# A change to a kernel

A Trainium2 kernel in raw Bass. Each change is traced through the code before it is run; then its result is given, and at the end why.

## The inputs

From the reference program:

~~~python
D_MODEL = 1024
BATCH = 1
SEQ = 128
DEPTH = 1
DEC_BATCH = 1
DEC_SEQ = 512
PAST_LEN = 128
GRID_W = 64
N_HEADS = 8
N_KV_HEADS = 2
GROUP = N_HEADS // N_KV_HEADS
HEAD_DIM = 64
ATTN_WIDTH = N_HEADS * HEAD_DIM
KV_WIDTH = N_KV_HEADS * HEAD_DIM
WINDOW = 128
BLOCK = 128
ROPE_THETA = 10000.0
AXIS_DIM = HEAD_DIM // 2
AXIS_FREQS = AXIS_DIM // 2
CONV_CH = D_MODEL - ATTN_WIDTH
CONV_K = 31
CONV_PAD = CONV_K // 2
IN_WIDTH = ATTN_WIDTH + 2 * KV_WIDTH + 2 * CONV_CH
MIX_WIDTH = ATTN_WIDTH + CONV_CH
N_KEYS = 128
N_EXPERTS = N_KEYS * N_KEYS
PEER_HEADS = 8
PEER_QDIM = 256
PEER_HALF = PEER_QDIM // 2
PEER_TOPK = 16
PEER_TOKEN_BLOCK = 128
EPS = 1e-6
kernel_name = "hybrid_dit_swa_conformer_peer_step"
_drawn_inputs = setup_inputs
def setup_inputs(seed: int = 0) -> dict:
    key = jax.random.key(seed)
    ks = jax.random.split(key, 24)
    f = jnp.float32
    n = lambda k, shape, s: jax.random.normal(k, shape, f) * s
    return {
        "x_prompt": n(ks[0], (BATCH, SEQ, D_MODEL), 1.0),
        "x_sample": n(ks[1], (DEC_BATCH, DEC_SEQ, D_MODEL), 1.0),
        "cache_k": n(ks[2], (DEC_BATCH, DEPTH, PAST_LEN, N_KV_HEADS, HEAD_DIM), 1.0),
        "cache_v": n(ks[3], (DEC_BATCH, DEPTH, PAST_LEN, N_KV_HEADS, HEAD_DIM), 1.0),
        "c": n(ks[4], (DEC_BATCH, D_MODEL), 1.0),
        "c_ctx": n(ks[5], (D_MODEL,), 1.0),
        "norm1": 1.0 + n(ks[6], (DEPTH, D_MODEL), 0.01),
        "norm2": 1.0 + n(ks[7], (DEPTH, D_MODEL), 0.01),
        "w_ada": n(ks[8], (DEPTH, D_MODEL, 6 * D_MODEL), 0.5 * D_MODEL ** -0.5),
        "b_ada": n(ks[9], (DEPTH, 6 * D_MODEL), 0.02),
        "w_in": n(ks[10], (DEPTH, D_MODEL, IN_WIDTH), D_MODEL ** -0.5),
        "w_out": n(ks[11], (DEPTH, MIX_WIDTH, D_MODEL), MIX_WIDTH ** -0.5),
        "q_norm": 1.0 + n(ks[12], (DEPTH, HEAD_DIM), 0.01),
        "k_norm": 1.0 + n(ks[13], (DEPTH, HEAD_DIM), 0.01),
        "attn_sink": n(ks[14], (DEPTH, N_HEADS), 0.5),
        "conv_dw": n(ks[15], (DEPTH, CONV_K, CONV_CH), CONV_K ** -0.5),
        "conv_dw_b": n(ks[16], (DEPTH, CONV_CH), 0.02),
        "conv_ln_g": 1.0 + n(ks[17], (DEPTH, CONV_CH), 0.01),
        "conv_ln_b": n(ks[18], (DEPTH, CONV_CH), 0.02),
        "conv_pw": n(ks[19], (DEPTH, CONV_CH, CONV_CH), CONV_CH ** -0.5),
        "peer_wq": n(ks[20], (DEPTH, D_MODEL, PEER_HEADS * PEER_QDIM), D_MODEL ** -0.5),
        "peer_keys": n(ks[21], (DEPTH, PEER_HEADS, 2, N_KEYS, PEER_HALF), PEER_HALF ** -0.5),
        "peer_u": n(ks[22], (DEPTH, N_EXPERTS, D_MODEL), D_MODEL ** -0.5),
        "peer_v": n(ks[23], (DEPTH, N_EXPERTS, D_MODEL), 1.0),
    }
def setup_inputs(seed=0):
    import zlib
    import numpy as np
    out = dict(_drawn_inputs(seed))
    spreads = {}
    factors = {'cache_k': 3.197,
     'cache_v': 11.356,
     'norm1': 5.718,
     'norm2': 11.131,
     'q_norm': 8.0,
     'k_norm': 5.518,
     'attn_sink': 8.0,
     'conv_dw_b': 4.348,
     'conv_ln_g': 36.58,
     'conv_ln_b': 17.754}
    for name, (base, spread) in spreads.items():
        noise = np.random.default_rng([zlib.crc32(name.encode()), seed]).standard_normal(out[name].shape)
        drawn = base * np.exp(spread * noise) if base else spread * noise
        out[name] = __import__('jax').numpy.asarray(drawn.astype(out[name].dtype))
    for name, factor in factors.items():
        out[name] = (out[name] * factor).astype(out[name].dtype)
    return out
~~~

## The kernel

This version passes the check below. Parts that the changes do not touch are left out, as marked.

~~~python
from contextlib import ExitStack
import concourse.bass as bass
from concourse import mybir
F32 = mybir.dt.float32
F32R = mybir.dt.float32r
BF16 = mybir.dt.bfloat16
U32 = mybir.dt.uint32
ACT = mybir.ActivationFunctionType
ALU = mybir.AluOpType
AX_X = mybir.AxisListType.X
P = 128
D = 1024
DC = D // P
T_L, T_P = 512, 128
N = T_L + T_P
TILES = N // P
TP = TILES - 1
ORDER = (4, 3, 2, 1, 0)
N_GATHER = 2
N_DENSE = TILES - N_GATHER
ND = N_DENSE * P
HEADS, KV, HD = 8, 2, 64
QC = HEADS * HD // P
QK = QC + 1
CC = 4
TAPS, PAD = 31, 15
NY = T_L + PAD + T_P
YP = T_L + PAD
PH = 8
SB = 2 * PH
TOP = 16
SLOTS = PH * TOP
KEYS = 128
EPS = 1e-6
SCALE = HD ** -0.5
MASKED = -1e30
RUNS = [(0, 1, 16), (1, 1, 8), (2, 1, 5), (3, 1, 4), (4, 1, 3), (5, 3, 2), (8, 8, 1)]
CAND = sum(n * w for _, n, w in RUNS)
RING = 4
N_ADA1, N_IN, N_ADA2, N_PW, N_OUT, N_WQ, N_ADA3 = 16, 14, 24, 4, 8, 16, 8
S_ADA1, S_IN, S_PW, S_OUT, S_WQ, S_ADA3, S_END = 0, 16, 54, 58, 66, 82, 90
ADA_G = 4
N_MID = N_ADA2 // ADA_G
ADA_H = ADA_G // 2
N_HALF = N_ADA2 // ADA_H
IN_KINDS = [("a", 0), ("g", 0), ("a", 1), ("g", 1), ("k", 0), ("a", 2), ("g", 2), ("q", 1), ("q", 2), ("a", 3), ("g", 3), ("q", 3), ("q", 4), ("v", 0)]
QK_BLOCK = [b for b, (kind, _) in enumerate(IN_KINDS) if kind in "kq"]
SUM_AFTER = {0: 5, 1: 8, 2: 9}
SPREAD_IN = {6: 0, 9: 1, 10: 2}
TURN_IN = {7: 0, 10: 1, 11: 2}
def in_block(b):
    return S_IN + b + ADA_H * min(b, N_HALF)
def half_block(i):
    return in_block(i) + 1
V_NORM1, V_NORM2, V_BADA, V_COND, V_QG, V_KG, V_CW, V_CB, V_LG, V_LB, V_SINK = 0, 8, 16, 64, 80, 81, 82, 206, 210, 214, 218
V_END = V_SINK + HEADS
C_ID, C_SEL, C_ROT, C_MASK, C_IOTA, C_SUM, C_COS, C_SIN, C_END = 0, 128, 130, 258, 898, 1026, 1028, 1540, 2052
COLS = 32
M_SH1, M_SC1, M_G1, M_SH2, M_SC2, M_G2 = (8 * i for i in range(6))
GSTEPS = SLOTS // 16
NUMBER_STEPS = 2 + len(RUNS)
HEAD_STEPS = 2 * 5 * TILES + len(RUNS) + 5 * TILES + 2
GR = 4
GB = 16
JB = 8
STEPS = KEYS // JB
TG = 32
NG = ND // TG
QUAD = 4
# ... lines 70 to 82 left out
UNITS = attention_units()
N_UNITS = len(UNITS)
SQ_UNIT = 6
TAP_OPS = TAPS + 1
def build(nc, x_in, wblk, vecs, consts, kctx, vctx, keys, table, ublk, vtab, y_out, o_k, o_v):
    ctx = ExitStack()
    with ctx:
        def sb(name, shape, dt=F32):
            return ctx.enter_context(nc.sbuf_tensor(name, shape, dt))
        def sem(name):
            return ctx.enter_context(nc.semaphore(name))
        x = sb("x", [P, DC, N])
        vec = sb("vec", [P, V_END])
        con = sb("con", [P, C_END])
# ... lines 97 to 116 left out
        def view(c0, *shape):
            n = 1
            for k in shape:
                n *= k
            flat = slab[:, c0:c0 + n]
            names = "abcd"[:len(shape)]
            if len(shape) == 1:
                return flat
            return flat.rearrange(f"p ({' '.join(names)}) -> p {' '.join(names)}", **dict(zip(names, shape)))
# ... lines 126 to 130 left out
        GLW = PAD + T_L + PAD + T_P + PAD
# ... lines 132 to 150 left out
        scr = view(25344, 2, TILES, P)
        hit = view(13824, TILES, CAND, TOP)
        place = view(22784, TILES * TOP * CAND // 2).bitcast(BF16).rearrange("p (t n k) -> p t n k", t=TILES, n=CAND)
        cand, cand2, eid = view(17824, TILES, CAND), view(18080, TILES, CAND), view(35456, TILES, CAND)
        hit_last = view(35712, N_GATHER, CAND, TOP)
        half, half_last = view(22784, TILES, TOP, CAND // 2), view(37312, N_GATHER, TOP, CAND // 2)
        ex = view(18608, TILES, PH, TOP)
        count = view(19248, CAND * TOP // 2).bitcast(BF16).rearrange("p (n k) -> p n k", n=CAND)
        accs = (view(9216, 2, D), view(23552, 2, D))
        e1u, e2u = (view(33792 + n, ND).bitcast(U32) for n in (0, ND))
        gnT, away = view(34560, ND), view(34944, 4, KEYS)
        hot_a, hot_b = view(15360, 4, 4, P), view(17408, 4, 4, P)
        gbuf = view(19456, 2, KEYS, TG)
        uraw, vraw = view(5120, 2, 2, DC, P), view(19456, 2, 2, D)
        rows = view(11264, GR, 2 * D)
        gin = view(33792, 2, NG, QUAD * TG)
        wgt = view(36864, 4, ND)
        slab_at = nc.lookup_mloc(slab).addr
        def split(name, c0, shape):
            return nc.alloc_sbuf_tensor_at(name, shape, F32R, offset=slab_at + 4 * c0)
        whi, uhi, vhi = split("whi", 0, [P, 2, ND]), split("uhi", 768, [P, 2, DC, P]), split("vhi", 3072, [P, 2, D])
        ulo, vlo, wlo = split("ulo", 5120, [P, 4, DC, P]), split("vlo", 19456, [P, 4, D]), split("wlo", 36864, [P, 4, ND])
        hhi, hlo = split("hhi", 27648, [P, DC, ND]), split("hlo", 30720, [P, DC, ND])
        g_dram = nc.dram_tensor("g_dram", [KEYS // QUAD, P, NG, QUAD * TG], F32).ap()
        psum = ctx.enter_context(nc.psum_tensor("psum", [P, 8, 512], F32))
        def bank(b, n=1):
            return psum[:, b:b + n, :].rearrange("p a n -> p (a n)")
# ... lines 178 to 181 left out
        znorm = sem("znorm"); rd_set = sem("rd_set"); root_summed = sem("root_summed"); root_inverse = sem("root_inverse"); rooted = sem("rooted"); rot_done = sem("rot_done"); rot_read = sem("rot_read"); qk_ready = sem("qk_ready"); sc_done = sem("sc_done")
        sc_read = sem("sc_read"); mx_ready = sem("mx_ready"); ex_done = sem("ex_done"); p_ready = sem("p_ready"); tp_done = sem("tp_done")
        tp_read = sem("tp_read"); pv_done = sem("pv_done"); attn_ready = sem("attn_ready"); conv_step = sem("conv_step")
        centred = sem("centred"); yscaled = sem("yscaled"); y_ready = sem("y_ready"); sk_done = sem("sk_done"); sk_read = sem("sk_read")
        shifted = sem("shifted"); exped = sem("exped"); picked = sem("picked"); found = sem("found"); looked = sem("looked")
        ranked = sem("ranked"); folded = sem("folded"); number_step = sem("number_step"); valued = sem("valued"); h2_tp = sem("h2_tp")
        h2_tok = sem("h2_tok"); dve_step = sem("dve_step"); topk_step = sem("topk_step"); paced = sem("paced")
        paced_pool = sem("paced_pool"); by_slot = sem("by_slot"); slot_number = sem("slot_number"); slot_set = sem("slot_set"); tried = sem("tried"); dense_looked = sem("dense_looked"); halves_set = sem("halves_set")
        hot_a_set = sem("hot_a_set"); hot_b_set = sem("hot_b_set"); hot_c_set = sem("hot_c_set"); away_set = sem("away_set")
        g_made = sem("g_made"); g_first = sem("g_first"); g_laid = sem("g_laid"); hsplit = sem("hsplit"); uhi_set = sem("uhi_set"); ulo_set = sem("ulo_set")
        vhi_set = sem("vhi_set"); vlo_set = sem("vlo_set"); act_done = sem("act_done"); gel_set = sem("gel_set"); w_set = sem("w_set")
        whi_set = sem("whi_set"); wlo_set = sem("wlo_set"); out_done = sem("out_done"); row_used = sem("row_used")
        ix_copied = sem("ix_copied"); dots = sem("dots"); gelued = sem("gelued"); coef = sem("coef"); acc_set = sem("acc_set")
        summed = sem("summed"); evacuated = sem("evacuated"); fin_tp = sem("fin_tp"); fin_read = sem("fin_read"); stored = sem("stored")
        kv_stored = sem("kv_stored")
        lead_in = [sem(f"lead_in{i}") for i in range(N_ADA1)]
        ring_in = [sem(f"ring_in{i}") for i in range(RING)]
        u_in, v_in, g_in, g_out = ([sem(f"{n}{i}") for i in range(2)] for n in ("u_in", "v_in", "g_in", "g_out"))
        row_in = [sem(f"row_in{i}") for i in range(GR)]
        block = ctx.enter_context(nc.Block())
        def V(col, n=1):
            return vec[:, col:col + n]
        ident = con[:, C_ID:C_ID + P]
        lin, stat = (bank(0, 2), bank(2, 2)), bank(4, 2)
        def g_group(b):
            per = P // TG
            return ORDER[N_GATHER + b // per] * per + b % per
        def token_of(b):
            return g_group(b * 4 // TG) * TG + b * 4 % TG
        def hot_a_split(b):
            return 1 if b % 4 == 3 else 2
        def final_src(k):
            return accs[k][:, 0, :] if k < N_GATHER else rows[:, k - N_GATHER, 0:D]
        @block.sync
        def _(sp):
            def load(blk, n):
                def one(j, i=None):
                    at = blk + j
                    src = wblk[at] if i is None else wblk[bass.ds(i * RING + at, 1)].rearrange("a p c n -> (a p) c n")
                    sp.wait_ge(blk_done, at - RING + 1 if i is None else i * RING + (at - RING + 1))
                    sp.dma_start(ring[:, at % RING], src).then_inc(ring_in[at % RING], 16)
                whole = n // RING
                with sp.Fori(0, whole) as i:
                    for j in range(RING):
                        one(j, i)
                for j in range(whole * RING, n):
                    one(j)
            sp.dma_start(vec[:], vecs).then_inc(ld_vec, 16)
            sp.dma_start(lead[0], wblk[0]).then_inc(lead_in[0], 16)
            sp.dma_start(x[:], x_in).then_inc(ld_x, 16)
            sp.dma_start(con[:, 0:C_ROT], consts[:, 0:C_ROT]).then_inc(ld_sel, 16)
            for j in range(1, N_ADA1):
                sp.dma_start(lead[j], wblk[j]).then_inc(lead_in[j], 16)
# ... lines 235 to 243 left out
            def u_pair(b, r):
                sp.dma_start(uraw[:, b].rearrange("p two c n -> p (two c n)"), ublk[r].rearrange("a p n -> (a p) n")).then_inc(u_in[b], 16)
            def v_pair(b, r):
                sp.dma_start(vraw[:, b].rearrange("p two n -> p (two n)"), vv[r].rearrange("a i n -> (a i) n")).then_inc(v_in[b], 16)
            def weights_quad(b, r):
                sp.dma_start(gin[:, b].rearrange("p g m -> p (g m)"), g_dram[r].rearrange("a i g m -> (a i) (g m)")).then_inc(g_in[b], 16)
            def load_quad(q_, odd, last=False):
                sp.wait_ge(act_done, 4 * q_ - 2)
                u_pair(0, bass.ds(2 * q_, 1))
                sp.wait_ge(out_done, 4 * q_ - 2)
                v_pair(0, bass.ds(2 * q_, 1))
                sp.wait_ge(act_done, 4 * q_)
                u_pair(1, bass.ds(2 * q_ + 1, 1))
                if not last:
                    sp.wait_ge(w_set, 4 * q_)
                    weights_quad(1 - odd, bass.ds(q_ + 1, 1))
                sp.wait_ge(out_done, 4 * q_)
                v_pair(1, bass.ds(2 * q_ + 1, 1))
            def group_out(b, q0, q1, done):
                sp.dma_start(g_dram[q0:q1, :, g_group(b), :].rearrange("q i m -> i q m"),
                             gbuf[:, b % 2].rearrange("p k t -> p (k t)").rearrange("p (q m) -> p q m", m=QUAD * TG)[:, q0:q1, :]).then_inc(done, 16)
            quads = KEYS // QUAD
            sp.wait_ge(blk_done, S_END)
            for b in range(2):
                u_pair(b, slice(b, b + 1))
            for b in range(NG - 1):
                sp.wait_ge(g_laid, 8 * (b + 1))
                group_out(b, 0, quads, g_out[b % 2])
            sp.wait_ge(g_laid, ND // 4)
            group_out(NG - 1, 0, 2, g_first)
            sp.wait_ge(g_out[0], 16 * (NG // 2))
            v_pair(0, slice(0, 1))
            sp.wait_ge(g_out[1], 16 * (NG // 2 - 1))
            sp.wait_ge(g_first, 16)
            for b in range(2):
                weights_quad(b, slice(b, b + 1))
            group_out(NG - 1, 2, quads, g_out[1])
            v_pair(1, slice(1, 2))
            sp.wait_ge(g_out[1], 16 * (NG // 2))
            with sp.Fori(0, (quads - 2) // 2) as i:
                load_quad(2 * i + 1, 1)
                load_quad(2 * i + 2, 0)
            load_quad(quads - 1, 1, True)
            for k in range(TILES):
                t = ORDER[k]
                sp.wait_ge(fin_read, DC * (k + 1))
# ... lines 290 to 292 left out
        def _(pe):
            def weights(seq, i=None):
                if seq < N_ADA1:
                    pe.wait_ge(lead_in[seq], 16)
                    return lead[seq]
                n = 16 * ((seq - N_ADA1) // RING + 1)
                pe.wait_ge(ring_in[seq % RING], n if i is None else i * 16 + n)
                return ring[:, seq % RING]
            def ada(seq, b, j0=0, j1=ADA_G):
                for j in range(j0, j1):
                    w = weights(seq + j - j0)
                    for c in range(DC):
                        at = COLS * (c % 4)
                        last = pe.matmul(psum[at:at + COLS, b, j * P:(j + 1) * P], scond[:, c, :], w[:, c, :], start=(c < 4), stop=(c >= DC - 4))
                    last.then_inc(blk_done, 1)
            def ada_turn(rows_, b, g):
                for j in range(ADA_G):
                    col = 2 * (ADA_G * g + j)
                    last = pe.matmul(psum[:, b, col:col + 2], rows_[:, j * P:(j + 1) * P], con[:, C_SEL:C_SEL + 2], start=True, stop=True)
                return last
            def both(dst, w, src, l0, p0, start, stop):
                pe.matmul(dst[:, 0:512], w, src[:, l0:l0 + T_L], start=start, stop=stop)
                return pe.matmul(dst[:, 512:N], w, src[:, p0:p0 + T_P], start=start, stop=stop)
            def column_sum(src, chunks, k):
                if k:
                    pe.wait_ge(sums_read, k)
                for c in range(chunks):
                    last = both(stat, ones[:], src[:, c, :], 0, T_L, c == 0, c == chunks - 1)
                last.then_inc(sums, 1)
            def linear(dst, w, src, chunks=DC, p0=T_L, fresh=None):
                for c in range(chunks):
                    if fresh is not None:
                        pe.wait_ge(h_ready, fresh + c + 1)
                    last = both(dst, w[:, c, :], src[:, c, :], 0, p0, c == 0, c == chunks - 1)
                last.then_inc(blk_done, 1)
# ... lines 328 to 341 left out
            def root_sums(c):
                pe.wait_ge(lin_act, QK_BLOCK[c] + 1)
                if c:
                    pe.wait_ge(znorm, c)
                else:
                    pe.wait_ge(ld_con, 48)
                    pe.wait_ge(sums_read, 1)
                for t in range(TILES):
                    at = 2 * P + KV * (TILES * c + t)
                    last = pe.matmul(psum[:, 5, at:at + KV], zsq[:, c % 2, t * P:(t + 1) * P], con[:, C_SUM:C_SUM + KV], start=True, stop=True)
                last.then_inc(root_summed, 1)
            def spread_root(c):
                pe.wait_ge(rooted, c + 1)
                if c:
                    pe.wait_ge(znorm, c)
                for t in range(TILES):
                    last = pe.matmul(stat[:, t * P:(t + 1) * P], roots[:, c % 2, t * P:(t + 1) * P], ident, start=True, stop=True)
                last.then_inc(spread, 1)
            def rotate(c, turns):
                pe.wait_ge(znorm, c + 1)
                pe.wait_ge(mod_set, 1 + turns)
                if c:
                    pe.wait_ge(rot_read, c)
                pe.matmul(psum[:, 6, :], con[:, C_ROT:C_ROT + P], z[:, c, 0:T_L], start=True, stop=True).then_inc(rot_done, 1)
            for b, (kind, _) in enumerate(IN_KINDS):
                g = b // 2
# ... lines 368 to 428 left out
            def turned(un):
                nk = UNITS[un][4]
                pe.wait_ge(rd_set, un + 1)
                for j in range(4):
                    k = 4 * un + j
                    if k >= 2:
                        pe.wait_ge(tp_read, k - 1)
                    for b in range(nk):
                        last = pe.matmul(psum[:, 2 * (k % 2), b * P:(b + 1) * P], sm[un % 3][:, j, b * P:(b + 1) * P], diag[:, un % 2, j, :],
                                         start=True, stop=True)
                    last.then_inc(tp_done, 1)
# ... lines 440 to 454 left out
            def conv_sum(src, b, chunks):
                for c in range(chunks):
                    pe.matmul(psum[:, b, :], ones[:], src[:, c, 0:512], start=(c == 0), stop=(c == chunks - 1))
                    last = pe.matmul(psum[:, b + 1, 0:NY - 512], ones[:], src[:, c, 512:NY], start=(c == 0), stop=(c == chunks - 1))
                last.then_inc(sums, 1)
# ... lines 460 to 490 left out
            def out_blocks(i, first):
                for j in range(RING):
                    pe.wait_ge(lin_dve, max(j - 1, 0) + 1 if first else i * RING + j)
                    linear(lin[j % 2], weights(S_OUT + j, None if first else i), mix)
# ... lines 495 to 516 left out
            def query_blocks(i, first):
                for j in range(RING):
                    pe.wait_ge(lin_act, N_IN + N_PW + max(j - 1, 0) if first else i * RING + (N_IN + N_PW + j - 1))
                    linear(lin[j % 2], weights(S_WQ + j, None if first else i), h, fresh=DC if first and j == 0 else None)
                    if first and j < 2:
                        key_scores(j)
                    elif not first or j > 2:
                        key_scores(j - 1, None if first else i)
# ... lines 525 to 569 left out
            def activations(n, jj):
                b = jj % 2
                pe.wait_ge(uhi_set, n + 1)
                pe.wait_ge(ulo_set, n + 1)
                pe.wait_ge(gel_set, n - 1)
                m_ = 0
                for c in range(DC):
                    for w, m in ((uhi[:, b], hhi), (uhi[:, b], hlo), (ulo[:, jj % 4], hhi)):
                        last = pe.matmul(psum[:, b, 0:ND], w[:, c, :], m[:, c, :], start=(m_ == 0), stop=(m_ == 3 * DC - 1))
                        m_ += 1
                last.then_inc(act_done, 1)
            def outputs(n, jj, start, stop):
                b, r = jj % 2, jj % 4
                for s_ in (whi_set, wlo_set, vhi_set, vlo_set):
                    pe.wait_ge(s_, n + 1)
                for t in range(N_DENSE):
                    part = slice(t * P, (t + 1) * P)
                    for half in range(2):
                        cols = slice(512 * half, 512 * (half + 1))
                        for k, (w, m) in enumerate(((whi[:, b], vhi[:, b]), (whi[:, b], vlo[:, r]), (wlo[:, r], vhi[:, b]))):
                            last = pe.matmul(psum[:, 2 + 2 * t + half, :], w[:, part], m[:, cols], start=start and k == 0, stop=stop and k == 2)
                last.then_inc(out_done, 1)
            pe.wait_ge(g_laid, ND // 4)
            for jj in range(JB):
                if jj >= 2:
# ... lines 595 to 614 left out
        def _(act):
            def add_shift(half, col):
                for c in range(DC):
                    act.wait_ge(scaled, DC * half + c + 1)
                    act.activation(h[:, c, 0:T_L], h[:, c, 0:T_L], ACT.Identity, bias=mod[:, col + c, 0:1])
                    act.activation(h[:, c, T_L:N], h[:, c, T_L:N], ACT.Identity, bias=mod[:, col + c, 1:2]).then_inc(h_ready, 1)
# ... lines 621 to 624 left out
            act.activation(h, x[:], ACT.Square).then_inc(squares, 1)
            def copy_rows(done, dst, b):
                act.wait_ge(blk_done, done)
                act.copy(dst, psum[:, b, :]).then_inc(row_copied, 1)
            groups1 = N_ADA1 // ADA_G
            for g in range(groups1):
# ... lines 631 to 635 left out
            for b, (kind, c) in enumerate(IN_KINDS):
                act.wait_ge(blk_done, in_block(b) + 1)
                src = lin[b % 2][:, 0:N]
                if kind == "v":
                    act.copy(vtok.rearrange("p t n -> p (t n)"), src).then_inc(lin_act, 1)
                elif kind in "kq":
                    act.copy(z[:, c, :], src)
# ... lines 643 to 665 left out
            def exps(un):
                b, nk = un % 3, UNITS[un][4]
                act.wait_ge(mx_ready, un + 1)
                for j in range(4):
                    act.activation(sm[b][:, j, 0:nk * P], sm[b][:, j, 0:nk * P], ACT.Exp, bias=nm[:, b, j:j + 1], accum_out=rs[:, b, j:j + 1])
                act.activation(es[:, b, :], sd[:, b, :], ACT.Exp).then_inc(ex_done, 1)
            def lay(un):
                nk = UNITS[un][4]
                if un >= 2:
                    act.wait_ge(pv_done, un - 1)
                for j in range(4):
                    k, at = 4 * un + j, 2 * (j % 2) + j // 2
                    act.wait_ge(tp_done, k + 1)
                    act.copy(pt[:, un % 2, 0:nk, at, :], psum[:, 2 * (k % 2), 0:nk * P].rearrange("p (k n) -> p k n", k=nk)).then_inc(tp_read, 1)
            def mixed(un):
                t, pair, _, _, _ = UNITS[un]
                act.wait_ge(pv_done, un + 1)
                act.copy(mix[:, 2 * pair:2 * pair + 2, t * P:(t + 1) * P],
                         psum[:, 1 + 2 * (un % 2), 0:2 * P].rearrange("p (h n) -> p h n", h=2)).then_inc(attn_ready, 1)
# ... lines 685 to 700 left out
            for b in range(N_PW):
                act.wait_ge(blk_done, S_PW + b + 1)
                act.copy(mix[:, QC + b, :], lin[b % 2][:, 0:N]).then_inc(lin_act, 1)
            with act.Fori(0, N_OUT) as i:
                act.wait_ge(lin_dve, i + 2)
# ... lines 706 to 710 left out
            act.wait_ge(h_ready, 2 * DC)
            act.copy(hhi[:], h[:, :, 0:ND]).then_inc(hsplit, 1)
            def queries(i, first):
                for j in range(RING):
                    act.wait_ge(blk_done, S_WQ + j + 1 if first else i * RING + (S_WQ + j + 1))
                    if not first:
                        act.wait_ge(sk_done, i * RING + (j + 1 - RING))
                    act.copy(q[:, j, :], lin[j % 2][:, 0:N]).then_inc(lin_act, 1)
            queries(0, True)
            with act.Fori(1, N_WQ // RING) as i:
                queries(i, False)
            for k in range(N_GATHER):
                for half in range(2):
                    act.wait_ge(h2_tp, 2 * k + half + 1)
                    act.copy(h2tok[:, k, 512 * half:512 * (half + 1)], psum[:, 2 * k + half, :]).then_inc(h2_tok, 1)
            for g in range(N_ADA3 // ADA_G):
                copy_rows(S_ADA3 + ADA_G * (g + 1), modrow[2][:, g], 4 + g)
            def u_lead(n, jj, first=False):
                act.wait_ge(u_in[jj // 2 % 2], n * 4 - 4 * (jj % 4) + 16)
                if not (first and jj < 2):
                    act.wait_ge(act_done, n - 1)
                act.copy(uhi[:, jj % 2], uraw[:, jj // 2 % 2, jj % 2]).then_inc(uhi_set, 1)
            act.wait_ge(shifted, 1)
            act.activation(ex, ex, ACT.Exp).then_inc(exped, 1)
            act.wait_ge(hsplit, 2)
            for n in range(2):
                u_lead(n, n, True)
            for k in range(N_DENSE):
                t = ORDER[N_GATHER + k]
                act.wait_ge(by_slot, k + 1)
                act.copy(eT[:, t * P:(t + 1) * P], psum[:, k, 0:P]).then_inc(slot_number, 1)
                act.copy(gT[:, t * P:(t + 1) * P], psum[:, k, P:2 * P])
                act.activation(gnT[:, t * P:(t + 1) * P], psum[:, k, P:2 * P], ACT.Copy, scale=-1.0).then_inc(slot_set, 1)
            def distance(b):
                if b % (P // 4) == 0:
                    act.wait_ge(halves_set, b * 4 // P + 1)
                col = token_of(b) + 3
                act.activation(away[:, b % 4, :], con[:, C_IOTA:C_IOTA + KEYS], ACT.Abs, bias=e2T[:, col:col + 1], scale=-1.0).then_inc(away_set, 1)
            def hot_row(b):
                col = token_of(b) + 3
                act.wait_ge(away_set, b + 1)
                if b >= 4:
                    act.wait_ge(g_made, b - 3)
                act.activation(hot_b[:, b % 4, 3, :], away[:, b % 4, :], ACT.Relu, bias=gT[:, col:col + 1], scale=gnT[:, col:col + 1])\
                    .then_inc(hot_c_set, 1)
            act.wait_ge(slot_set, N_DENSE)
            for b in range(3):
                distance(b)
            for b in range(2):
                hot_row(b)
            for b in range(ND // 4):
                if b + 3 < ND // 4:
                    distance(b + 3)
                if b + 2 < ND // 4:
                    hot_row(b + 2)
                group, m = divmod(b, TG // 4)
                act.wait_ge(g_made, b + 1)
                if m == 0 and group >= 2:
                    act.wait_ge(g_out[group % 2], 16 * (group // 2))
                act.copy(gbuf[:, group % 2, :, 4 * m:4 * m + 4],
                         psum[:, 4 + b % 4, :].rearrange("p (t k) -> p k t", t=4)).then_inc(g_laid, 1)
            gwf = gw[:].rearrange("p t s -> p (t s)")
            def v_lead(n, jj, first=False):
                act.wait_ge(v_in[jj // 2 % 2], n * 4 - 4 * (jj % 4) + 16)
                if not (first and jj < 2):
                    act.wait_ge(out_done, n - 1)
                act.copy(vhi[:, jj % 2, :], vraw[:, jj // 2 % 2, jj % 2, :]).then_inc(vhi_set, 1)
            def gelu(n, jj):
                act.wait_ge(act_done, n + 1)
                act.activation(wgt[:, jj % 4, :], psum[:, jj % 2, 0:ND], ACT.Gelu).then_inc(gel_set, 1)
            def w_lead(n, jj):
                act.wait_ge(w_set, n + 1)
                act.copy(whi[:, jj % 2, :], wgt[:, jj % 4, :]).then_inc(whi_set, 1)
            def coefficients(n, jj, static=False):
                for e in range(2):
                    at = 2 * (jj % JB) + e
                    act.wait_ge(dots, 2 * n + (e + 1))
                    act.activation(ge[:, at:at + 1], av[:, at:at + 1], ACT.Gelu).then_inc(gelued, 1)
                    act.wait_ge(gelued, 2 * n + (e + 1))
                    g_col = slice(2 * n + e, 2 * n + e + 1) if static else bass.ds(2 * n + e, 1)
                    act.activation(cf[:, at:at + 1], gwf[:, g_col], ACT.Copy, scale=ge[:, at:at + 1]).then_inc(coef, 1)
# ... lines 792 to 816 left out
            for t in range(N_DENSE):
                k = N_GATHER + t
                act.wait_ge(out_done, KEYS)
                act.wait_ge(summed, N_GATHER)
                act.copy(final_src(k), bank(2 + 2 * ORDER[k], 2)).then_inc(evacuated, 1)
        @block.vector
        def _(v):
            steps = [0]
            def step(ins):
                steps[0] += 1
                return ins.then_inc(dve_step, 1)
            def settle():
                v.wait_ge(dve_step, steps[0])
            def read_mod(k, b, n, col):
                v.wait_ge(ada_tp, k)
                bias = V(V_BADA + col, n).unsqueeze(2).broadcast_to([P, n, 2])
                v.tensor_tensor(mod[:, col:col + n, :], psum[:, b, 0:2 * n].rearrange("p (c k) -> p c k", k=2), bias, ALU.add).then_inc(mod_set, 1)
                v.wait_ge(mod_set, k)
            def norm_gain(half, scale_col, norm_col):
                for k in range(2):
                    step(v.scalar_tensor_tensor(out=gain[:, half, k, :], in0=mod[:, scale_col:scale_col + DC, k], scalar=1.0,
                                                in1=V(norm_col, DC), op0=ALU.add, op1=ALU.mult))
                settle()
            def inverse_mean(k, r, src, width):
                v.wait_ge(sums, k)
                v.tensor_scalar(r, src, 1.0 / width, EPS, ALU.mult, ALU.add).then_inc(sums_read, 1)
                v.wait_ge(sums_read, k)
                v.reciprocal(r, r).then_inc(inverse, 1)
            def rms_scale(half, root_k):
                v.wait_ge(root, root_k)
                for c in range(DC):
                    v.scalar_tensor_tensor(out=h[:, c, 0:T_L], in0=x[:, c, 0:T_L], scalar=gain[:, half, 0, c:c + 1], in1=rb[:, 0:T_L],
                                           op0=ALU.mult, op1=ALU.mult)
                    v.scalar_tensor_tensor(out=h[:, c, T_L:N], in0=x[:, c, T_L:N], scalar=gain[:, half, 1, c:c + 1], in1=rb[:, T_L:N],
                                           op0=ALU.mult, op1=ALU.mult).then_inc(scaled, 1)
# ... lines 852 to 867 left out
            def gate(c, ready):
                v.wait_ge(lin_act, ready)
                step(v.tensor_tensor(gl[:, c, PAD:PAD + T_L], ga[:, c], gg[:, c], ALU.mult))
                step(v.tensor_tensor(gl[:, c, 2 * PAD + T_L:GLW - PAD], gap[:, c], ggp[:, c], ALU.mult))
                settle()
# ... lines 873 to 882 left out
            def inverse_root(c):
                v.wait_ge(root_summed, c + 1)
                at = 2 * P + KV * TILES * c
                step(v.tensor_scalar(rr[:, c, :], psum[:, 5, at:at + KV * TILES], 1.0 / HD, EPS, ALU.mult, ALU.add))
                settle()
                v.reciprocal(rr[:, c, :], rr[:, c, :]).then_inc(root_inverse, 1)
            def unit_root(c):
                v.wait_ge(spread, c + 1)
                v.scalar_tensor_tensor(out=z[:, c, :], in0=z[:, c, :], scalar=V(V_QG if c else V_KG), in1=stat[:, 0:N],
                                       op0=ALU.mult, op1=ALU.mult).then_inc(znorm, 1)
                v.wait_ge(znorm, c + 1)
                if c >= 2:
                    v.wait_ge(qk_ready, c - 1)
                step(v.tensor_tensor(rope[:, c % 2, 0, :], z[:, c, 0:T_L], con[:, C_COS:C_COS + T_L], ALU.mult))
            def place_turn(c):
                v.wait_ge(rot_done, c + 1)
                v.tensor_tensor(rope[:, c % 2, 1, :], psum[:, 6, :], con[:, C_SIN:C_SIN + T_L], ALU.mult).then_inc(rot_read, 1)
                settle()
                v.wait_ge(rot_read, c + 1)
                v.tensor_tensor(z[:, c, 0:T_L], rope[:, c % 2, 0, :], rope[:, c % 2, 1, :], ALU.add).then_inc(qk_ready, 1)
# ... lines 903 to 948 left out
            def reciprocals(un):
                b = un % 3
                v.wait_ge(ex_done, un + 1)
                step(v.tensor_tensor(rd[:, b, :], rs[:, b, :], es[:, b, :], ALU.add))
                settle()
                step(v.reciprocal(rd[:, b, :], rd[:, b, :]))
                settle()
                if un >= 2:
                    v.wait_ge(tp_done, 4 * (un - 1))
                v.tensor_tensor(diag[:, un % 2], ident.unsqueeze(1).broadcast_to([P, 4, P]), rd[:, b, :].unsqueeze(2).broadcast_to([P, 4, P]), ALU.mult)\
                    .then_inc(rd_set, 1)
# ... lines 960 to 964 left out
            for un in range(N_UNITS):
# ... lines 966 to 969 left out
                if un < 2:
                    v.wait_ge(sums_read, 2)
                    v.wait_ge(conv_step, CC * TAP_OPS)
                    for c in range(2 * un, 2 * un + 2):
                        v.tensor_tensor(y[:, c, :], y[:, c, :], rb, ALU.subtract).then_inc(centred, 1)
                if un == SQ_UNIT - 3:
                    v.wait_ge(centred, CC)
# ... lines 977 to 1005 left out
            v.wait_ge(scaled, 2 * DC)
            v.wait_ge(hsplit, 1)
            v.tensor_tensor(hlo[:], h[:, :, 0:ND], hhi[:].bitcast(F32), ALU.subtract).then_inc(hsplit, 1)
            def hold():
                v.sem_inc(paced, 1)
            def numbers(i):
                v.wait_ge(folded, i * TILES)
                v.tensor_reduce(ef[:, :, bass.ds((i - 1) * TOP, TOP)], half, AX_X, ALU.add).then_inc(looked, 1)
            def search(i, first):
                k = [0]
                def tk(ins):
                    k[0] += 1
                    return ins.then_inc(topk_step, 1)
                def own():
                    v.wait_ge(topk_step, i * HEAD_STEPS + (1 + k[0]))
                    hold()
                for s_ in range(2):
                    def sc(t):
                        return psum[:, 4 + 2 * s_ + t // 4, (t % 4) * P:(t % 4 + 1) * P]
# ... lines 1025 to 1074 left out
                assert k[0] == HEAD_STEPS
            v.tensor_copy(count, con[:, C_IOTA:C_IOTA + CAND].unsqueeze(2).broadcast_to([P, CAND, TOP])).then_inc(topk_step, 1)
            search(0, True)
            with v.Fori(1, PH) as i:
# ... lines 1079 to 1081 left out
            def tried_numbers(k):
                t = N_GATHER + k
                v.tensor_tensor(hit[:, t], place[:, t], eid[:, t, :].unsqueeze(2).broadcast_to([P, CAND, TOP]), ALU.mult).then_inc(tried, 1)
            def dense_numbers(k):
                t = N_GATHER + k
                v.wait_ge(tried, k + 1)
                v.tensor_reduce(ef[:, t, (PH - 1) * TOP:PH * TOP], hit[:, t].rearrange("p n k -> p k n"), AX_X, ALU.add).then_inc(dense_looked, 1)
            def u_rest(n, jj):
                v.wait_ge(uhi_set, n + 1)
                v.tensor_tensor(ulo[:, jj % 4], uraw[:, jj // 2 % 2, jj % 2], uhi[:, jj % 2].bitcast(F32), ALU.subtract).then_inc(ulo_set, 1)
            exh = ex.rearrange("p t h k -> p (t h) k")
            v.wait_ge(found, PH)
# ... lines 1094 to 1109 left out
            for k in range(N_DENSE):
# ... lines 1111 to 1121 left out
                for b in range(k * P // 4, (k + 1) * P // 4):
                    if b >= 4:
                        v.wait_ge(g_made, b - 3)
                    for m in range(3):
                        col = token_of(b) + m
# ... lines 1127 to 1132 left out
                if k == 0:
                    v.wait_ge(folded, TILES * (PH - 1) + N_GATHER)
                    v.tensor_reduce(ef[:, 0:N_GATHER, (PH - 1) * TOP:PH * TOP], half_last, AX_X, ALU.add)\
                        .then_inc(looked, 1)
                    v.wait_ge(looked, PH)
                    step(v.tensor_copy(idxu[:, 0:N_GATHER], ef[:, 0:N_GATHER]))
                    settle()
                    for n in range(2):
                        u_rest(n, n)
            v.wait_ge(acc_set, 1)
            v.wait_ge(h2_tok, 2 * N_GATHER)
            def w_rest(n, jj):
                v.wait_ge(whi_set, n + 1)
                v.wait_ge(w_set, n + 1)
                v.tensor_tensor(wlo[:, jj % 4, :], wgt[:, jj % 4, :], whi[:, jj % 2, :].bitcast(F32), ALU.subtract).then_inc(wlo_set, 1)
            def v_rest(n, jj):
                v.wait_ge(vhi_set, n + 1)
                v.tensor_tensor(vlo[:, jj % 4, :], vraw[:, jj // 2 % 2, jj % 2, :], vhi[:, jj % 2, :].bitcast(F32), ALU.subtract).then_inc(vlo_set, 1)
            def weigh(n, jj):
                v.wait_ge(gel_set, n + 1)
                v.wait_ge(g_in[jj // QUAD], 2 * n - 2 * jj + 16)
                m = jj % QUAD
                wb = wgt[:, jj % 4, :].rearrange("p (g t) -> p g t", t=TG)
                v.tensor_tensor(wb, wb, gin[:, jj // QUAD, :, m * TG:(m + 1) * TG], ALU.mult).then_inc(w_set, 1)
            def dot(n, jj, k, e):
                sl = 2 * jj + e
                v.wait_ge(row_in[sl % GR], 8 * n - 8 * (jj % (GR // 2)) + 16)
                v.scalar_tensor_tensor(out=rows[:, sl % GR, 0:D], in0=rows[:, sl % GR, 0:D], scalar=1.0, in1=h2tok[:, k, :],
                                       op0=ALU.mult, op1=ALU.mult, accum_out=av[:, sl:sl + 1]).then_inc(dots, 1)
            def add_row(n, jj, k, e, first=False):
                sl = 2 * jj + e
                v.wait_ge(coef, 2 * n + (e + 1))
                if not first:
                    v.wait_ge(row_used, 2 * n + e)
                v.scalar_tensor_tensor(out=accs[k][:, e, :], in0=rows[:, sl % GR, D:2 * D], scalar=cf[:, sl:sl + 1], in1=accs[k][:, e, :],
                                       op0=ALU.mult, op1=ALU.add).then_inc(row_used, 1)
            def expert_step(i, k, first=False, last=False):
                for jj in range(JB):
                    n = i * JB + jj
                    v_rest(n, jj)
                    if not (last and jj == JB - 1 or first and jj == 0):
                        u_rest(n + 1, (jj + 1) % JB)
                    weigh(n, jj)
                    dot(n, jj, k, 0)
                    w_rest(n, jj)
                    dot(n, jj, k, 1)
                    for e in range(2):
                        add_row(n, jj, k, e, first and jj == 0 and e == 0)
            expert_step(0, 0, True)
            for k in range(N_GATHER):
                if k == 1:
                    v.wait_ge(acc_set, 2)
                    expert_step(GSTEPS, 1)
                with v.Fori(k * GSTEPS + 1, (k + 1) * GSTEPS - k) as i:
# ... lines 1187 to 1189 left out
            for k in range(N_GATHER):
                v.tensor_tensor(accs[k][:, 0, :], accs[k][:, 0, :], accs[k][:, 1, :], ALU.add).then_inc(summed, 1)
            for k in range(TILES):
                t = ORDER[k]
# ... lines 1194 to 1200 left out
        def _(pool):
            pool.memset(scond[:], 0.0).then_inc(cond_zero, 1)
            pool.memset(ones[:], 1.0).then_inc(ones_set, 1)
            def look_up(i, tiles, hit, half):
# ... lines 1205 to 1208 left out
                pool.sem_inc(paced_pool, 1)
                pool.tensor_scalar(bestf[:, :, 0, :], bestf[:, :, 0, :], float(KEYS), None, ALU.mult).then_inc(number_step, 1)
                pool.wait_ge(number_step, i * NUMBER_STEPS + 2)
                at = 0
# ... lines 1213 to 1227 left out
            idxf = idxu[:].rearrange("p t s -> p (t s)")
            def fetch_pair(n, jj, copies, static=False, wait=True):
                q_ = jj % JB
                half = q_ // 4
                if q_ % 4 == 0:
                    pool.tensor_copy(ixr[:, half, :], idxf[:, 2 * n:2 * n + 8] if static else idxf[:, bass.ds(2 * n, 8)]).then_inc(ix_copied, 1)
                    pool.wait_ge(ix_copied, copies)
                for e in range(2):
                    sl = 2 * q_ + e
                    if wait:
                        pool.wait_ge(row_used, 2 * n + (e + 1 - GR))
                    pool.sem_inc(paced_pool, 1)
                    pool.indirect_dma_start(out=rows[:, sl % GR, :], out_offset=None, in_=table,
                                            in_offset=bass.IndirectOffsetOnAxis(ap=ixr[:, half, sl % 8:sl % 8 + 1], axis=0)).then_inc(row_in[sl % GR], 16)
            pool.wait_ge(row_copied, (N_ADA1 + N_ADA2 + N_ADA3) // ADA_G)
            pool.wait_ge(ada_tp, 2 + N_MID)
            pool.wait_ge(hsplit, 2)
            pool.wait_ge(h2_tok, 2 * N_GATHER)
            pool.memset(accs[0], 0.0).then_inc(acc_set, 1)
            for k in range(N_DENSE):
                pool.wait_ge(halves_set, k + 1)
                if k == N_DENSE - 1:
                    fetch_pair(0, 0, 1, True, False)
                for b in range(k * P // 4, (k + 1) * P // 4):
                    if b >= 4:
                        pool.wait_ge(g_made, b - 3)
                    col = token_of(b)
                    for m in range(hot_a_split(b)):
                        last = pool.tensor_scalar(hot_a[:, b % 4, m, :], con[:, C_IOTA:C_IOTA + KEYS], e1T[:, col + m:col + m + 1], None, ALU.is_equal)
                    last.then_inc(hot_a_set, 1)
            pool.wait_ge(g_made, ND // 4)
            fetch_pair(1, 1, 1, True, False)
            pool.wait_ge(g_out[1], 16 * (NG // 2))
            pool.memset(accs[1], 0.0).then_inc(acc_set, 1)
            for n in range(2, JB + 1):
                fetch_pair(n, n, n // 4 + 1, True)
            with pool.Fori(1, STEPS - 1) as i:
                for jj in range(JB):
                    fetch_pair(i * JB + (jj + 1), jj + 1, i * 2 + ((jj + 1) // 4 + 1))
            for jj in range(JB - 1):
                n = KEYS - JB + jj + 1
                fetch_pair(n, jj + 1, n // 4 + 1, True)
    return nc
def constants():
    import numpy as np
    con = np.zeros((P, C_END), np.float32)
    con[:, C_ID:C_ID + P] = np.eye(P)
    for j in range(0, P, COLS):
        con[j, C_SEL] = con[j + 1, C_SEL + 1] = 1.0
# ... lines 1277 to 1298 left out
def kernel(x_prompt, x_sample, cache_k, cache_v, c, c_ctx, norm1, norm2, w_ada, b_ada, w_in, w_out, q_norm, k_norm, attn_sink,
# ... lines 1300 to 1303 left out
    def by_feature(x):
        x = np.asarray(x)
        return np.ascontiguousarray(x.reshape(x.shape[0], -1, P).transpose(2, 1, 0))
    def blocks(w):
        w = np.asarray(w)
        w = w.reshape(w.shape[0] // P, P, w.shape[1] // P, P).transpose(2, 1, 0, 3)
        return np.pad(w, ((0, 0), (0, 0), (0, DC - w.shape[2]), (0, 0)))
# ... lines 1311 to 1327 left out
    def put(col, x):
        x = np.asarray(x)
        vecs[:, col:col + x.shape[1]] = x
# ... lines 1331 to 1334 left out
    put(V_QG, np.tile(np.asarray(q_norm[0]), 2)[:, None])
    put(V_KG, np.tile(np.asarray(k_norm[0]), 2)[:, None])
# ... lines 1337 to 1356 left out
    args = [nc.dram_tensor(n, x.shape, F32, kind="ExternalInput").ap() for n, x in ins.items()]
    args += [nc.dram_tensor(n, x, F32, kind="ExternalOutput").ap() for n, x in outs.items()]
    build(nc, *args)
    got = run_bass_kernel_spmd(nc, [ins], core_ids=[0]).results[0]
    def by_token(y):
        return np.ascontiguousarray(y.transpose(2, 1, 0).reshape(1, y.shape[2], D))
# ... lines 1363 to 1366 left out
~~~

## The check

Each version is built for the chip and then run in the instruction-level simulator with its race detector on. The run must end, and the outputs must be finite and agree with the reference within bounds. A version can fail by a data race, a semaphore race, a deadlock, NaN or inf, wrong values, a read of memory that it has not written, or a refusal by the build. The simulator fills memory that was never written with NaN and refuses most reads of bytes that still belong to an earlier tile.

## Change 1, to the kernel above

~~~diff
--- before.py
+++ after.py
@@ -157,14 +157,16 @@
         ex = view(18608, TILES, PH, TOP)
         count = view(19248, CAND * TOP // 2).bitcast(BF16).rearrange("p (n k) -> p n k", n=CAND)
         accs = (view(9216, 2, D), view(23552, 2, D))
-        e1u, e2u = (view(33792 + n, ND).bitcast(U32) for n in (0, ND))
-        gnT, away = view(34560, ND), view(34944, 4, KEYS)
+        e1u, e2u = (view(3072 + n, ND).bitcast(U32) for n in (0, ND))
+        gnT, away = view(3840, ND), view(4224, 4, KEYS)
         hot_a, hot_b = view(15360, 4, 4, P), view(17408, 4, 4, P)
         gbuf = view(19456, 2, KEYS, TG)
+        v_first = con[:, C_COS:C_COS + D]
         uraw, vraw = view(5120, 2, 2, DC, P), view(19456, 2, 2, D)
         rows = view(11264, GR, 2 * D)
         gin = view(33792, 2, NG, QUAD * TG)
         wgt = view(36864, 4, ND)
+        warm = sb("warm", [P, 1])
         slab_at = nc.lookup_mloc(slab).addr
         def split(name, c0, shape):
             return nc.alloc_sbuf_tensor_at(name, shape, F32R, offset=slab_at + 4 * c0)
@@ -188,7 +190,7 @@
         h2_tok = sem("h2_tok"); dve_step = sem("dve_step"); topk_step = sem("topk_step"); paced = sem("paced")
         paced_pool = sem("paced_pool"); by_slot = sem("by_slot"); slot_number = sem("slot_number"); slot_set = sem("slot_set"); tried = sem("tried"); dense_looked = sem("dense_looked"); halves_set = sem("halves_set")
         hot_a_set = sem("hot_a_set"); hot_b_set = sem("hot_b_set"); hot_c_set = sem("hot_c_set"); away_set = sem("away_set")
-        g_made = sem("g_made"); g_first = sem("g_first"); g_laid = sem("g_laid"); hsplit = sem("hsplit"); uhi_set = sem("uhi_set"); ulo_set = sem("ulo_set")
+        g_made = sem("g_made"); first_in = sem("first_in"); gin_laid = sem("gin_laid"); gin_part = sem("gin_part"); g_laid = sem("g_laid"); hsplit = sem("hsplit"); uhi_set = sem("uhi_set"); ulo_set = sem("ulo_set")
         vhi_set = sem("vhi_set"); vlo_set = sem("vlo_set"); act_done = sem("act_done"); gel_set = sem("gel_set"); w_set = sem("w_set")
         whi_set = sem("whi_set"); wlo_set = sem("wlo_set"); out_done = sem("out_done"); row_used = sem("row_used")
         ix_copied = sem("ix_copied"); dots = sem("dots"); gelued = sem("gelued"); coef = sem("coef"); acc_set = sem("acc_set")
@@ -266,18 +268,22 @@
             sp.wait_ge(blk_done, S_END)
             for b in range(2):
                 u_pair(b, slice(b, b + 1))
-            for b in range(NG - 1):
+            sp.dma_start(v_first, vtab[0:KEYS * KEYS:KEYS, :]).then_inc(first_in, 16)
+            for b in range(NG - 2):
                 sp.wait_ge(g_laid, 8 * (b + 1))
                 group_out(b, 0, quads, g_out[b % 2])
+            for b in range(2):
+                sp.wait_ge(g_out[b], 16 * (NG // 2 - 1))
+            for b in range(2):
+                g_last = g_group(NG - 1) + 1
+                for g0, g1, done in ((0, g_last - 2, gin_part), (g_last, NG, g_in[b])):
+                    sp.dma_start(gin[:, b, g0:g1].rearrange("p g m -> p (g m)"), g_dram[b, :, g0:g1, :].rearrange("i g m -> i (g m)")).then_inc(done, 16)
+            sp.wait_ge(g_laid, 8 * (NG - 1))
+            group_out(NG - 2, 0, quads, g_out[0])
+            sp.wait_ge(g_out[0], 16 * (NG // 2))
+            sp.dma_start(vraw[:, 0, 1], vtab[1:KEYS * KEYS:KEYS, :]).then_inc(v_in[0], 16)
             sp.wait_ge(g_laid, ND // 4)
-            group_out(NG - 1, 0, 2, g_first)
-            sp.wait_ge(g_out[0], 16 * (NG // 2))
-            v_pair(0, slice(0, 1))
-            sp.wait_ge(g_out[1], 16 * (NG // 2 - 1))
-            sp.wait_ge(g_first, 16)
-            for b in range(2):
-                weights_quad(b, slice(b, b + 1))
-            group_out(NG - 1, 2, quads, g_out[1])
+            group_out(NG - 1, 0, quads, g_out[1])
             v_pair(1, slice(1, 2))
             sp.wait_ge(g_out[1], 16 * (NG // 2))
             with sp.Fori(0, (quads - 2) // 2) as i:
@@ -753,6 +759,7 @@
                     act.wait_ge(g_made, b - 3)
                 act.activation(hot_b[:, b % 4, 3, :], away[:, b % 4, :], ACT.Relu, bias=gT[:, col:col + 1], scale=gnT[:, col:col + 1])\
                     .then_inc(hot_c_set, 1)
+            act.activation(warm[:], con[:, C_IOTA:C_IOTA + 1], ACT.Gelu)
             act.wait_ge(slot_set, N_DENSE)
             for b in range(3):
                 distance(b)
@@ -771,6 +778,10 @@
                          psum[:, 4 + b % 4, :].rearrange("p (t k) -> p k t", t=4)).then_inc(g_laid, 1)
             gwf = gw[:].rearrange("p t s -> p (t s)")
             def v_lead(n, jj, first=False):
+                if first and jj == 0:
+                    act.wait_ge(first_in, 16)
+                    act.copy(vhi[:, 0, :], v_first).then_inc(vhi_set, 1)
+                    return
                 act.wait_ge(v_in[jj // 2 % 2], n * 4 - 4 * (jj % 4) + 16)
                 if not (first and jj < 2):
                     act.wait_ge(out_done, n - 1)
@@ -1139,15 +1150,22 @@
                     settle()
                     for n in range(2):
                         u_rest(n, n)
+            for b in (NG - 2, NG - 1):
+                v.wait_ge(g_laid, 8 * (b + 1))
+                v.tensor_copy(gin[:, :, g_group(b), :], gbuf[:, b % 2, 0:2 * QUAD, :].rearrange("p (q k) t -> p q (k t)", q=2)).then_inc(gin_laid, 1)
+            v.wait_ge(gin_laid, 2)
+            v.wait_ge(gin_part, 32)
+            v.wait_ge(g_out[0], 16 * (NG // 2))
             v.wait_ge(acc_set, 1)
             v.wait_ge(h2_tok, 2 * N_GATHER)
             def w_rest(n, jj):
                 v.wait_ge(whi_set, n + 1)
                 v.wait_ge(w_set, n + 1)
                 v.tensor_tensor(wlo[:, jj % 4, :], wgt[:, jj % 4, :], whi[:, jj % 2, :].bitcast(F32), ALU.subtract).then_inc(wlo_set, 1)
-            def v_rest(n, jj):
+            def v_rest(n, jj, first=False):
                 v.wait_ge(vhi_set, n + 1)
-                v.tensor_tensor(vlo[:, jj % 4, :], vraw[:, jj // 2 % 2, jj % 2, :], vhi[:, jj % 2, :].bitcast(F32), ALU.subtract).then_inc(vlo_set, 1)
+                whole = v_first if first and jj == 0 else vraw[:, jj // 2 % 2, jj % 2, :]
+                v.tensor_tensor(vlo[:, jj % 4, :], whole, vhi[:, jj % 2, :].bitcast(F32), ALU.subtract).then_inc(vlo_set, 1)
             def weigh(n, jj):
                 v.wait_ge(gel_set, n + 1)
                 v.wait_ge(g_in[jj // QUAD], 2 * n - 2 * jj + 16)
@@ -1169,7 +1187,7 @@
             def expert_step(i, k, first=False, last=False):
                 for jj in range(JB):
                     n = i * JB + jj
-                    v_rest(n, jj)
+                    v_rest(n, jj, first)
                     if not (last and jj == JB - 1 or first and jj == 0):
                         u_rest(n + 1, (jj + 1) % JB)
                     weigh(n, jj)
@@ -1257,10 +1275,11 @@
                     last.then_inc(hot_a_set, 1)
             pool.wait_ge(g_made, ND // 4)
             fetch_pair(1, 1, 1, True, False)
-            pool.wait_ge(g_out[1], 16 * (NG // 2))
-            pool.memset(accs[1], 0.0).then_inc(acc_set, 1)
             for n in range(2, JB + 1):
                 fetch_pair(n, n, n // 4 + 1, True)
+            pool.wait_ge(g_out[1], 16 * (NG // 2))
+            pool.wait_ge(gin_laid, 2)
+            pool.memset(accs[1], 0.0).then_inc(acc_set, 1)
             with pool.Fori(1, STEPS - 1) as i:
                 for jj in range(JB):
                     fetch_pair(i * JB + (jj + 1), jj + 1, i * 2 + ((jj + 1) // 4 + 1))
~~~

### Trace

1. The diff, hunk by hunk.
 - Views: `e1u`, `e2u` move from columns 33792 and 34176 to 3072 and 3456. `gnT` moves to 3840, `away` to 4224. `v_first` aliases `con[:, 1028:2052]`. `warm` is a new [P,1] tensor.
 - Semaphores: `g_first` goes; `first_in`, `gin_laid`, `gin_part` come.
 - sync: V step 0 goes to `v_first`. `gin` is loaded in parts after ten groups. Group 10 is written out, V step 1 goes to `vraw[:, 0, 1]`, then group 11 is written whole.
 - scalar: a Gelu on `warm`; `v_lead` has a first case reading `v_first`.
 - vector: two copies from `gbuf` to `gin`, four new wait lines (one of them in the copy loop), and `v_rest` may read `v_first`.
 - gpsimd: `accs[1]` is cleared after `fetch_pair` 2 to 8, with an extra wait on `gin_laid`.

2. Numbers. ND = 384, NG = 12, quads = 32, 96 hot batches. `g_group(0..3)` = 8..11, `g_group(4..7)` = 4..7, `g_group(8..11)` = 0..3. So g_last = 4, and the parts are groups 0:2 and 4:12. The vector copies fill `g_group(10)` = 2 and `g_group(11)` = 3. Together the four pieces cover all 12 groups once.

3. Are the ten groups in DRAM before `gin` is read? sync waits for both `g_out` at 16*5 = 80. Groups 0,2,4,6,8 raise `g_out[0]` and 1,3,5,7,9 raise `g_out[1]`. Group 10 is issued only after these waits, so no later increment can fill either count. The parts read g_groups 8-11, 4-7, 0 and 1, all landed. DRAM ordering holds.

4. What did the early `gin` write land on? `gin` is 33792..36864. `eid` (35456..35706) and `hit_last` (35712..37312) overlap it; the four moved views no longer do. `g_out` at 80 on both implies batch 79 laid, so vector is in its k = 2 hot rows. Before those, at the end of k = 0, it ran `v.wait_ge(folded, TILES * (PH - 1) + N_GATHER)`, which covers gpsimd's use of `hit_last`. `dense_numbers` waits `tried`, covering the `eid` reads on vector, though the call sites are left out. The old tenants are finished.

5. Does 3072..4736 hold anything live? `vhi` is 3072..5120, `uhi` is 768..2816 and `uraw` starts at 5120, so only `vhi` among the printed late views overlaps. `v_lead` is defined after the scalar batch loop, whose last trip waits `g_made` 96; by then every hot row has been consumed, with its `e1T`, `e2T`, `gnT` and `away` reads. Could earlier data still sit there? `u_lead` already writes nearby 768..2816 after `shifted`, and the vector writes of `e1u` follow `found`. The early slab views are left out, so their placement cannot be checked.

6. `v_first` covers the cosine and sine tables, 1028..2052. `C_SUM` ends at 1028 and `C_IOTA` is 898..1026, so the hot rows and distances are untouched. The DMA follows `blk_done` at 90, after all input, output and query blocks. The table reads feed `rot_read` and `qk_ready`, long before that. D = 1024 fits exactly.

7. Are the V rows right? Stationary `hot_a` compares with e1 and `hot_b` with e2, so `gbuf` has e1 on partitions and k = e2. Numbers are e1*128 + e2. Step 0 needs rows 0,128,..., which `vtab[0:16384:128]` gives. Step 1 starts at 1 and ends at 16257: 128 rows, in bounds. The shape of `vtab` in `kernel` and the definition of `vv` are left out, but a row table is consistent with `v_pair`.

8. V counts. `v_lead(1, 1)` waits `v_in[0]` at 4 - 4 + 16 = 16, met by the new step 1 DMA. `v_lead(0, 0, ...)` waits `first_in`; its call is left out. `v_rest(0, 0, True)` comes from `expert_step(0, 0, True)` and waits `vhi_set` 1, hence `first_in`. A later use of `vraw[:, 0, 0]` comes after `load_quad(1)`, which raises `v_in[0]` to 32, matching n = 4: 16 - 0 + 16.

9. `gbuf[0]` is 19456..23552, `gbuf[1]` 23552..27648. The vector copy of group 10 reads keys 0..7, columns 19456..19712. Can the V DMAs overwrite that? Step 1 lands at 20480..21504 and pair 1 at 21504..23552, so neither touches it, and `g_out[0]` at 96 closes group 10's DMA read. `vlo[:, 0]` at 19456 is vector's own write, issued after waits for `gin_laid` 2 and `g_out[0]` 96. The group 11 copy reads 23552..23808, overlapped by `accs[1]`; gpsimd waits both `g_out[1]` 96 and `gin_laid` 2 before the memset. The skipped `vraw[:, 0, 0]` slot is what keeps this disjoint.

10. Copy layout: source [P, 8, 32] regrouped as [P, 2, 128] with (k t) inner; destination `gin[:, :, g, :]` is [P, 2, 128]. `weigh` takes `m * TG` columns of it, the same order. Both operands are SBUF, legal on VectorE. The neighbouring DMA parts write columns 0..256 and 512..1536 of each half and the copies write 256..512: disjoint bytes.

11. `gin` readers. `weigh(0, 0)` needs `g_in[0]` 16; n = 4 needs `g_in[1]` 16. Each is raised by the 4:12 part. The 0:2 parts raise `gin_part` to 32 in total, a full count of both DMAs, waited by vector. The Trainium skill's DMA page warns about a partial count with two DMAs on one semaphore; here nothing waits for 16. Refills wait on `w_set`, behind all these.

12. Deadlock? Vector waits `g_laid` 88 and 96 after issuing all its hot rows; gpsimd's hot rows precede its own waits. scalar group 10 needs `g_out[0]` 80, whose DMAs are issued before the `g_laid` 88 wait on sync. gpsimd's `fetch_pair(8)` needs `row_used` up to 14, which vector reaches at n = 6 using `accs[0]` and `acc_set` 1. `acc_set` 2 is needed only at k = 1, after the memset. The descriptor fetch order and `ix_copied` counts are unchanged. No cycle appears.

13. `warm` is written once and never read, its input is loaded iota, and it costs a few bytes; the space total cannot be formed. `g_first` has no remaining printed use. Semaphores grow by two.

14. Weighing: every printed new access closes. The riskiest is the early `gbuf`-to-`gin` path beside V loads into the same buffer, closed by disjoint columns plus `v.wait_ge(g_out[0], 16 * (NG // 2))` and `pool.wait_ge(gin_laid, 2)`. What remains open is an unseen early tenant of 3072..4736, the unseen `v_lead` call, and the builder's handling of the stepped slice. The forecast is a pass.

Verdict before the run: it passes the check (chance of passing: 82 in 100).

### Result

The version passed the check. It also gave the right result on a Trainium2 chip.

## Why change 1 passed

A near version produced NaN or inf:

~~~text
NonfiniteError: g_dram has 32768 nan elements, 20%
~~~

From that version to this one:

~~~diff
--- before.py
+++ after.py
@@ -191,5 +191,5 @@
         paced_pool = sem("paced_pool"); by_slot = sem("by_slot"); slot_number = sem("slot_number"); slot_set = sem("slot_set"); tried = sem("tried"); dense_looked = sem("dense_looked"); halves_set = sem("halves_set")
         hot_a_set = sem("hot_a_set"); hot_b_set = sem("hot_b_set"); hot_c_set = sem("hot_c_set"); away_set = sem("away_set")
-        g_made = sem("g_made"); first_in = sem("first_in"); gin_laid = sem("gin_laid"); g_laid = sem("g_laid"); hsplit = sem("hsplit"); uhi_set = sem("uhi_set"); ulo_set = sem("ulo_set")
+        g_made = sem("g_made"); first_in = sem("first_in"); gin_laid = sem("gin_laid"); gin_part = sem("gin_part"); g_laid = sem("g_laid"); hsplit = sem("hsplit"); uhi_set = sem("uhi_set"); ulo_set = sem("ulo_set")
         vhi_set = sem("vhi_set"); vlo_set = sem("vlo_set"); act_done = sem("act_done"); gel_set = sem("gel_set"); w_set = sem("w_set")
         whi_set = sem("whi_set"); wlo_set = sem("wlo_set"); out_done = sem("out_done"); row_used = sem("row_used")
@@ -276,5 +276,7 @@
                 sp.wait_ge(g_out[b], 16 * (NG // 2 - 1))
             for b in range(2):
-                sp.dma_start(gin[:, b, 0:NG - 2].rearrange("p g m -> p (g m)"), g_dram[b, :, 0:NG - 2, :].rearrange("i g m -> i (g m)")).then_inc(g_in[b], 16)
+                g_last = g_group(NG - 1) + 1
+                for g0, g1, done in ((0, g_last - 2, gin_part), (g_last, NG, g_in[b])):
+                    sp.dma_start(gin[:, b, g0:g1].rearrange("p g m -> p (g m)"), g_dram[b, :, g0:g1, :].rearrange("i g m -> i (g m)")).then_inc(done, 16)
             sp.wait_ge(g_laid, 8 * (NG - 1))
             group_out(NG - 2, 0, quads, g_out[0])
@@ -1151,6 +1153,7 @@
             for b in (NG - 2, NG - 1):
                 v.wait_ge(g_laid, 8 * (b + 1))
-                v.tensor_copy(gin[:, :, b, :], gbuf[:, b % 2, 0:2 * QUAD, :].rearrange("p (q k) t -> p q (k t)", q=2)).then_inc(gin_laid, 1)
+                v.tensor_copy(gin[:, :, g_group(b), :], gbuf[:, b % 2, 0:2 * QUAD, :].rearrange("p (q k) t -> p q (k t)", q=2)).then_inc(gin_laid, 1)
             v.wait_ge(gin_laid, 2)
+            v.wait_ge(gin_part, 32)
             v.wait_ge(g_out[0], 16 * (NG // 2))
             v.wait_ge(acc_set, 1)
~~~

The easiest break is the early load of `gin`, issued when only ten of the twelve groups are in `g_dram`. The index there is not the order of production: `g_group(b)` gives 8..11, 4..7, 0..3 for b = 0..11. So the two groups still missing are 2 and 3, in the middle of the array.

The near version loaded `gin[:, b, 0:NG - 2]`, groups 0..9, which includes 2 and 3. Each such read covers 128 * 10 * 128 = 163840 elements, of which 128 * 2 * 128 = 32768 were never written: 20%, exactly the message. Its vector copy also went to `gin[:, :, b, :]`, groups 10 and 11. By the code this would have put groups 2 and 3 in the wrong place; the run stopped before showing that.

In the passing version `((0, g_last - 2, gin_part), (g_last, NG, g_in[b]))` with `g_last` = 4 reads 0:2 and 4:12, all covered by `g_out` at 80 on both semaphores. The copies fill `g_group(b)` = 2 and 3 from `gbuf`. `v.wait_ge(gin_part, 32)` requires both small loads in full before `weigh`.

The deciding rule comes from the code and the message: a DRAM read may cover only groups already written, counted by the permuted index.

The trace in hindsight. The forecast was right. Steps 2 and 3 decided it: they computed `g_group(10)` = 2, `g_group(11)` = 3 and `g_last` = 4, then matched every part read to a group already landed. Step 10 tied the copies to columns 256..512 of each half.



Step 5 rested on unseen early tenants of 3072..4736, step 4 on the left-out `look_up` and `dense_numbers` calls, step 7 on the left-out matmul operands and `vv`, and step 8 on the `v_lead` call. The pass settles these for the simulator, along with the stepped slice of `vtab`; the chip run gave the right result too.

To carry over. When a load is moved ahead of the last writes of a DRAM array whose groups are produced through a permutation such as `g_group`, compute the indices of the groups still missing and check that the load skips exactly those and that the on-chip copies fill exactly those.
